# A change to a kernel

A Trainium2 kernel in raw Bass. Each change is traced through the code before it is run; then its result is given, and at the end why.

## The inputs

From the reference program:

~~~python
D_MODEL = 2048
BATCH = 1
SEQ = 256
DEPTH = 1
HEAD_DIM = 128
N_HEADS = D_MODEL // HEAD_DIM
N_FOX_HEADS = N_HEADS // 2
N_NSA_HEADS = N_HEADS - N_FOX_HEADS
NSA_GROUP = 4
NSA_KV_HEADS = N_NSA_HEADS // NSA_GROUP
D_MIX = (N_FOX_HEADS + N_NSA_HEADS) * HEAD_DIM
CMP_BLOCK = 32
CMP_STRIDE = 16
SLC_BLOCK = 64
SLC_TOPK = 16
WINDOW = 512
Q_BLOCK = 128
D_FF = -(-8 * D_MODEL // (3 * 256)) * 256
RMS_EPS = 1e-6
NEG_INF = -1e30
FORCE_SCORE = 1e9
FOX_W = N_FOX_HEADS * HEAD_DIM
NSA_W = N_NSA_HEADS * HEAD_DIM
KV_W = NSA_KV_HEADS * HEAD_DIM
IN_SPLITS = (FOX_W, FOX_W, FOX_W, N_FOX_HEADS, NSA_W, KV_W, KV_W, KV_W, KV_W, KV_W, KV_W, 3 * N_NSA_HEADS)
IN_WIDTH = sum(IN_SPLITS)
N_ATTN_HEADS = 8
ATTN_WIDTH = N_ATTN_HEADS * HEAD_DIM
N_CONV_GROUPS = 8
CONV_CH = N_CONV_GROUPS * HEAD_DIM
MIX_WIDTH = ATTN_WIDTH + CONV_CH
IN_COLS = 3 * ATTN_WIDTH + 2 * CONV_CH
CONV_K = 31
MOBA_BLOCK = 256
MOBA_TOPK = 3
Q_CHUNK = 128
N_MOD = 6
LN_EPS = 1e-5
NEG_INF_2 = -1e30
def setup_inputs(seed=0):
    out = dict(first_inputs(seed))
    for name, value in second_inputs(seed + 1).items():
        if name != "x":
            out[name + "_2"] = value
    return out
def setup_inputs(seed=0):
    import zlib
    import numpy as np
    out = dict(_drawn_inputs(seed))
    spreads = {}
    factors = {'attn_norm': 4.545,
     'fox_q_norm': 8.0,
     'fox_k_norm': 8.0,
     'nsa_q_norm': 8.0,
     'cmp_k_norm': 8.0,
     'slc_k_norm': 8.0,
     'win_k_norm': 8.0,
     'cmp_pos_k': 28.553,
     'cmp_pos_v': 7.786,
     'ffn_norm': 3.858,
     'mix_pre_g_2': 8.0,
     'mix_post_g_2': 181.127,
     'conv_b_2': 57.04,
     'conv_ln_g_2': 171.843,
     'conv_ln_b_2': 179.377,
     'ffn_pre_g_2': 182.105,
     'ffn_post_g_2': 200.0}
    for name, (base, spread) in spreads.items():
        noise = np.random.default_rng([zlib.crc32(name.encode()), seed]).standard_normal(out[name].shape)
        drawn = base * np.exp(spread * noise) if base else spread * noise
        out[name] = __import__('jax').numpy.asarray(drawn.astype(out[name].dtype))
    for name, factor in factors.items():
        out[name] = (out[name] * factor).astype(out[name].dtype)
    return out
~~~

## The kernel

This version passes the check below. Parts that the changes do not touch are left out, as marked.

~~~python
def build_two_blocks(nc, io, out):
    import concourse.bass as bass
    from concourse import mybir
    from contextlib import ExitStack
    F32, F32R = mybir.dt.float32, mybir.dt.float32r
    ACT = mybir.ActivationFunctionType
    ALU = mybir.AluOpType
    AX = mybir.AxisListType
    P = 128
    T, D = io["x"].shape[1], io["x"].shape[2]
    TT = T // P
    KD = D // P
    FF = io["w_gate"].shape[2]
    HD = io["fox_q_norm"].shape[1]
    FOX_H = io["fox_forget_bias"].shape[1]
    NSA_H, NSA_G = 8, 2
    HPG = NSA_H // NSA_G
    CW = 512
# ... lines 19 to 23 left out
    CMP_STRIDE, CMP_BLOCK = 16, io["cmp_pos_k"].shape[1]
# ... lines 25 to 27 left out
    BIG = 1e30
# ... lines 29 to 54 left out
    IN1 = [(0, ("normed", "fq", 0)), (CW, ("normed", "fq", 4)), (2 * CW, ("normed", "fk", 0)),
# ... lines 56 to 59 left out
    S_IN1 = []
# ... lines 61 to 65 left out
    SMALL_OUT = 5
# ... lines 67 to 92 left out
    def ffn(tag, dst, ada_list, f):
# ... lines 94 to 98 left out
        for g, n in enumerate(groups):
# ... lines 100 to 127 left out
            while j < n:
# ... lines 129 to 132 left out
                if trips > 1:
                    body, _ = pair(j, trips, nxt)
                    steps.append(dict(loop=trips, body=body))
                else:
                    body, _ = pair(j, 1, nxt)
# ... lines 138 to 194 left out
    def note(steps, last):
        for s in steps:
            for trip in range(s.get("loop", 1)):
                for c in s.get("body", [s]):
                    p = c["prev"]
                    C = c["C"] + 2 * trip
# ... lines 201 to 209 left out
    READ, n_free = {}, [0, 0]
# ... lines 211 to 217 left out
    JOBS = []
    for h in range(FOX_H):
        JOBS.append(dict(q="fq", k="fk", v="fv", h=h, kv=h, o=h, chunk=h, first=True, last=True, gate=None,
                         table="mask", decay=True, cmp=False))
# ... lines 222 to 227 left out
        JOBS.append(dict(q="mq", k="mk", v="mv", h=h, kv=h, o=N_OUT_1 + h, chunk=h, first=True, last=True,
                         gate=None, table="mask2", decay=False, cmp=False))
    top = ExitStack()
    with top:
        def sb(name, shape, dt=F32, scope=None, side=None):
            kw = {"side": side} if side else {}
            return (scope or top).enter_context(nc.sbuf_tensor(name, shape, dt, **kw))
        def sem(name):
            return top.enter_context(nc.semaphore(name))
# ... lines 237 to 242 left out
        ysb = sb("ysb", [P, TT, CW])
        zsb = sb("zsb", [P, TT, CW])
        ident = sb("ident", [P, P])
# ... lines 246 to 294 left out
        A = ExitStack()
        heads = {n: sb(n, [P, k, T], F32, A) for n, k in
                 (("fq", FOX_H), ("fk", FOX_H), ("nq", NSA_H), ("kc", NSA_G), ("vc", NSA_G), ("ks", NSA_G),
                  ("kw", NSA_G))}
        vals = {n: sb(n, [P, TT, k, HD], F32, A) for n, k in (("fv", FOX_H), ("vs", NSA_G), ("vw", NSA_G))}
# ... lines 300 to 314 stand in the diff
        kc_ss = sb("kc_ss", [64, 3], F32, A)
        kcmpT = sb("kcmpT", [P, 64], F32, A)
        vcmp = sb("vcmp", [P, NSA_G, HD], F32, A)
        cmp_min = sb("cmp_min", [P, TT * NSA_H], F32, A)
        cmp_sum = sb("cmp_sum", [P, TT * NSA_H], F32, A)
        row_min1 = sb("row_min1", [P, 2, TT], F32, A)
        row_sum1 = sb("row_sum1", [P, 2, TT], F32, A)
        row_inv1 = sb("row_inv1", [P, 2, TT], F32, A)
        A.close()
# ... lines 324 to 346 left out
        bank = [top.enter_context(nc.psum_tensor(f"bank{i}", [P, CW], F32)) for i in range(8)]
# ... lines 348 to 350 left out
        MISC = [bank[6], bank[7]]
        raw_loaded = [sem(f"raw_loaded{i}") for i in range(RAW_SLOTS)]
        hi_done, lo_done, parts_used = sem("hi_done"), sem("lo_done"), sem("parts_used")
        acc_free = [sem("acc_free0"), sem("acc_free1")]
        params_loaded, small_loaded = sem("params_loaded"), sem("small_loaded")
        x_loaded = [sem(f"x_loaded{t}") for t in range(TT)]
        tables_made = sem("tables_made")
        cols_turned, cols_ready = sem("cols_turned"), sem("cols_ready")
        c_ready = sem("c_ready")
        ss_act, ms_ready, std_ready, rstd_ready = (sem("ss_act"), sem("ms_ready"), sem("std_ready"),
                                                   sem("rstd_ready"))
        xn_ready_a, xn_ready_d, xn_turned, full_ready = (sem("xn_ready_a"), sem("xn_ready_d"), sem("xn_turned"),
                                                         sem("full_ready"))
        y_gated, small_folded = sem("y_gated"), sem("small_folded")
        act_hi_done, act_lo_done = sem("act_hi_done"), sem("act_lo_done")
        ws_split_hi, ws_split, small_mm, small_out = (sem("ws_split_hi"), sem("ws_split"), sem("small_mm"),
                                                      sem("small_out"))
        head_sq, head_std_ready = sem("head_sq"), sem("head_std_ready")
        turned, turn_out_a, turn_out_d = sem("turned"), sem("turn_out_a"), sem("turn_out_d")
        glu_sig, glu_ready = sem("glu_sig"), sem("glu_ready")
        sig_ready, h_ready, h_turned = sem("sig_ready"), sem("h_ready"), sem("h_turned")
        mid_hi_done, mid_lo_done = sem("mid_hi_done"), sem("mid_lo_done")
        ada_loaded = [sem("ada_loaded0"), sem("ada_loaded1")]
        ada_bias_loaded, ada_used, ada_summed, ada_out = (sem("ada_bias_loaded"), sem("ada_used"),
                                                          sem("ada_summed"), sem("ada_out"))
        gate_loaded = sem("gate_loaded")
# ... lines 377 to 383 stand in the diff
        scored, reduced, exped, scaled, p_turned, p_out, pv_done = (
            sem("scored"), sem("reduced"), sem("exped"), sem("scaled"), sem("p_turned"), sem("p_out"),
            sem("pv_done"))
        o_hi, o_lo = sem("o_hi"), sem("o_lo")
        uT_zero, conv_pool, conv_dve = sem("uT_zero"), sem("conv_pool"), sem("conv_dve")
        ln_sum, ln_d, ln_sq, ln_var, ln_std, ln_y, ln_silu, ln_hi, ln_lo = (
            sem("ln_sum"), sem("ln_d"), sem("ln_sq"), sem("ln_var"), sem("ln_std"), sem("ln_y"), sem("ln_silu"),
            sem("ln_hi"), sem("ln_lo"))
        x_updated, out_stored = sem("x_updated"), sem("out_stored")
        chain_d, chain_a, chain_p = sem("chain_d"), sem("chain_a"), sem("chain_p")
        READ_SEM = {"gate": sig_ready, "up": h_ready, "glu": glu_sig, ("free", 0): acc_free[0],
                    ("free", 1): acc_free[1]}
        def wait_read(eng, C, r=None):
            key, value = READ[C]
            eng.wait_ge(READ_SEM[key], at(value, r, 2))
# ... lines 399 to 410 left out
        def keep(eng, prev, t, put, done):
# ... lines 412 to 422 left out
            elif kind == "plain":
                g = -SCALE if prev[1] == "mq" else 1.0
                put(heads[prev[1]][:, prev[2]:prev[2] + HPC, cols_t], v(0, 4), g).then_inc(done, 1)
            else:
                k = HPC if kind == "normed" else NSA_G
# ... lines 428 to 433 stand in the diff
            for s in steps:
                if "loop" in s:
                    with eng.Fori(0, s["loop"]) as r:
                        for c in s["body"]:
                            do(c, r)
# ... lines 439 to 441 left out
        def _(sp):
# ... lines 443 to 460 left out
            def ada_load(c, r, i):
                a = c["ada"]
                unit = a["A"] + i
# ... lines 464 to 469 left out
                if a["half"] == 0 and i == 0:
                    if unit < 2:
                        sp.wait_ge(tables_made, 2)
                    sp.dma_start(ada_bias[0:1, :], io["ada_b_2"][0:1, bass.ds(n0, CW)]).then_inc(ada_bias_loaded, 16)
            def load(c, r):
                for u in range(c["nu"]):
# ... lines 476 to 479 left out
                    if R == 0:
                        sp.dma_start(w_small[:, :, 0:FOX_H], W["w_in"][:, :, o_ff:o_ff + FOX_H]).then_inc(small_loaded, 16)
                        sp.dma_start(w_small[:, :, FOX_H:N_SMALL], W["w_in"][:, :, o_gt:o_gt + 3 * NSA_H]).then_inc(
# ... lines 483 to 486 left out
                    ada_at = ADA_LATE if c is S_OUT2[0] else ADA_AT
# ... lines 488 to 491 left out
            run(S_IN1, sp, load)
# ... lines 493 to 499 left out
            c0 = S_OUT1[0]
            for u in range(RAW_SLOTS):
                slot_free(c0["R"] + u, None, 0)
                sp.dma_start(raw[:, (c0["R"] + u) % RAW_SLOTS],
                             W["w_out"][:, KPU * u:KPU * u + KPU, 0:CW]).then_inc(
                    raw_loaded[(c0["R"] + u) % RAW_SLOTS], 16)
            def load_out1(c, r):
                if c is c0:
# ... lines 508 to 537 left out
        def _(pool):
            n = [0]
            def link(ins):
                n[0] += 1
                ins.then_inc(chain_p, 1)
                pool.wait_ge(chain_p, n[0])
            for i, val in enumerate((1e-6, 1e-5, 1.0, 0.0)):
                link(pool.memset(consts[:, i:i + 1], val))
            link(pool.memset(ident[:, :], 0.0))
            link(pool.affine_select(out=ident[:, :], in_=ident[:, :], pattern=[[-1, P]],
                                    compare_op=ALU.not_equal, fill=1.0, base=0, channel_multiplier=1))
# ... lines 549 to 556 stand in the diff
            link(pool.iota(dist[:, :], pattern=[[-1, T]], base=P, channel_multiplier=1,
                           allow_small_or_imprecise_dtypes=True))
            for h in range(NSA_H):
                slope = 2.0 ** (-8.0 * (h + 1) / NSA_H)
                link(pool.tensor_scalar(alibi[:, h, :], dist[:, :], slope, None, ALU.mult))
                link(pool.tensor_tensor(alibi[:, h, :], alibi[:, h, :], mask[:, :], ALU.add))
            pat = [[P, TT], [0, NSA_H], [-CMP_STRIDE, 32]]
            base = -(CMP_BLOCK - 1)
            link(pool.iota(cmp_tab[:, :, :, :], pattern=pat, base=base, channel_multiplier=1,
                           allow_small_or_imprecise_dtypes=True))
            for h in range(NSA_H):
                slope = 2.0 ** (-8.0 * (h + 1) / NSA_H)
                link(pool.tensor_scalar(cmp_tab[:, :, h, :], cmp_tab[:, :, h, :], slope, None, ALU.mult))
            link(pool.affine_select(out=cmp_tab[:, :, :, :], in_=cmp_tab[:, :, :, :], pattern=pat,
                                    compare_op=ALU.is_ge, fill=BIG, base=base, channel_multiplier=1))
            pool.memset(ada_bias[:, :], 0.0)
            link(pool.memset(cmp_ok[:, :, :], 1.0))
            link(pool.affine_select(out=cmp_ok[:, :, :], in_=cmp_ok[:, :, :], pattern=[pat[0], pat[2]],
                                    compare_op=ALU.is_ge, fill=0.0, base=base, channel_multiplier=1))
            pool.memset(vcmp[:, :, :], 0.0).then_inc(tables_made, 1)
# ... lines 577 to 582 left out
            link(pool.affine_select(out=mask2[:, :], in_=mask2[:, :], pattern=[[-1, T]], compare_op=ALU.is_ge,
                                    fill=BIG, base=P, channel_multiplier=1))
# ... lines 585 to 588 left out
            for k in range(CONV_K):
                for g in CONV_POOL:
# ... lines 591 to 593 left out
                    if k == 0:
                        ins = pool.tensor_scalar(convT[:, g, t0:], src, wk, cols[:, 86 + g:87 + g], ALU.mult, ALU.add)
                        link(ins)
                    else:
                        link(pool.tensor_scalar(conv_tmp[:, 0, t0:], src, wk, None, ALU.mult))
# ... lines 599 to 604 left out
        def _(pe):
            pe.wait_ge(tables_made, 1)
            pe.wait_ge(params_loaded, 16 * N_PARAM)
            pe.transpose(MISC[0][:, 0:110], rows0[0:110, :], ident[0:110, 0:110])
            pe.transpose(MISC[0][:, 128:192], rows1[:, :], ident[0:64, 0:64])
            for g in range(CONV_G):
                ins = pe.transpose(MISC[1][:, 32 * g:32 * g + CONV_K], conv_rows[:, g * P:(g + 1) * P],
                                   ident[0:CONV_K, 0:CONV_K])
# ... lines 613 to 645 left out
            def small_fold():
                pe.wait_ge(small_folded, 1)
                for t in range(TT):
                    for part in range(2):
                        ins = pe.matmul(MISC[0][:, t * N_SMALL:(t + 1) * N_SMALL],
                                        ysb[0:2 * N_SMALL, 0, t * P:(t + 1) * P],
                                        ident[0:2 * N_SMALL, part * N_SMALL:(part + 1) * N_SMALL],
                                        start=(part == 0), stop=(part == 1))
                ins.then_inc(small_mm, 1)
            def consume(prev, C, r):
                if prev is None or prev[0] in ("value", "keep_a", "add", "gate"):
                    return
                if prev[0] == "up":
# ... lines 659 to 662 left out
                    for t in range(TT):
                        for c in range(HPC):
                            ins = pe.transpose(TURN[t][:, c * P:(c + 1) * P], zsb[:, t, c * P:(c + 1) * P], ident[:, :])
# ... lines 666 to 676 left out
                for t in range(TT):
                    for c in range(k):
                        ins = pe.transpose(TURN[t][:, c * P:(c + 1) * P], ysb[:, t, c * P:(c + 1) * P], ident[:, :])
                ins.then_inc(turned, 1)
            def gemm(c, r, before=lambda u: None, after=lambda u: None):
# ... lines 682 to 684 left out
                for u in range(nu):
# ... lines 686 to 706 left out
                            ins = pe.matmul(A_[t][:, :], l_, w_hi[:, s, kk, :], start=False,
                                            stop=(k == KPU * nu - 1))
                    ins.then_inc(parts_used, 1)
                    after(u)
                    if u == min(4, nu - 3):
# ... lines 712 to 724 stand in the diff
                        if a["blk"] >= 1:
                            pe.wait_ge(ada_out, at(a["blk"], r, 1))
                        if a["kind"] == "col":
                            for j in range(4):
                                ins = pe.matmul(MISC[0][:, j:j + 1], ada_acc[:, j * P:(j + 1) * P], ones[:, 0:1],
                                                start=True, stop=True)
                        else:
                            ins = pe.matmul(MISC[0][:, :], ones[:, :], ada_acc[:, :], start=True, stop=True)
                        ins.then_inc(ada_summed, 1)
            def attend(j0, j1, cost, prob, probT, hook=lambda i: None):
                def scores(j):
                    b, s = JOBS[j], bank[j % 2]
                    if j - j0 >= 2:
                        pe.wait_ge(reduced, 2 * (j - 1))
                    q, k = heads[b["q"]], heads[b["k"]]
                    for t, c0, n in ((0, 0, P), (1, P, T)):
                        ins = pe.matmul(s[:, c0:c0 + n], q[:, b["h"], t * P:(t + 1) * P], k[:, b["kv"], 0:n],
# ... lines 742 to 751 stand in the diff
                    if j - j0 >= 2:
                        pe.wait_ge(p_out, j - 1)
                    for c in range(3):
                        ins = pe.transpose(bank[2 + j % 2][:, c * P:(c + 1) * P], prob[:, j % 2, c * P:(c + 1) * P],
                                           ident[:, :])
                    ins.then_inc(p_turned, 1)
                def values(j):
                    b = JOBS[j]
                    o = bank[4 + b["o"] % 2]
                    pe.wait_ge(p_out, j + 1)
                    if b["first"] and j > j0 and b["o"] - JOBS[j0]["o"] >= 2:
# ... lines 763 to 773 left out
                for i in range(j0, j1 + 3):
                    if i < j1:
                        scores(i)
                    if j0 + 2 <= i < j1 + 2:
                        turn(i - 2)
                    if i >= j0 + 3:
                        values(i - 3)
                    hook(i)
            first_gemm(S_IN1[0], 0)
            run(S_IN1[1:], pe, gemm)
# ... lines 784 to 790 stand in the diff
                if i in (-1, 0):
                    kind, blk = i + 1, (blk_k, blk_v)[i + 1]
                    pe.wait_ge(blk_zero, kind + 1)
                    pe.wait_ge(blk_ready, kind + 1)
                    for j in range(4):
                        R = R_CMP + 4 * kind + j
                        pe.wait_ge(raw_loaded[R % RAW_SLOTS], 16 * (R // RAW_SLOTS + 1))
                        w = raw[:, R % RAW_SLOTS].rearrange("p a n -> p (a n)")
                        for l in range(8):
                            ins = pe.matmul(MISC[kind][0:64, 0:HD], blk[:, 8 * j + l, :], w[:, l * HD:(l + 1) * HD],
                                            start=(j + l == 0), stop=(j == 3 and l == 7))
                        ins.then_inc(cmp_used, 1)
                if i == 1:
                    pe.wait_ge(kc_n, 1)
                    pe.transpose(MISC[0][:, T:T + 64], kcn[:, :], ident[0:64, 0:64]).then_inc(kc_turned, 1)
                if i == 3:
                    pe.wait_ge(kc_ready, 1)
                    pe.wait_ge(vc_ready, 1)
                    for h in range(NSA_H):
                        for t in range(TT):
                            g = h // HPG
                            c0 = (t * NSA_H + h) * 32
                            ins = pe.matmul(MISC[1][:, c0:c0 + 32], heads["nq"][:, h, t * P:(t + 1) * P],
                                            kcmpT[:, 32 * g:32 * g + 32], start=True, stop=True)
                    ins.then_inc(cmp_scored, 1)
                if i == 8:
                    pe.wait_ge(cmp_p, 1)
                    for hh in range(2):
                        for t in range(TT):
                            src = cmp_prob[:, t * NSA_H + hh * 4:t * NSA_H + hh * 4 + 4, :].rearrange(
                                "p h n -> p (h n)")
                            ins = pe.transpose(MISC[0][:, (hh * TT + t) * P:(hh * TT + t + 1) * P], src, ident[:, :])
# ... lines 823 to 835 left out
            def layer_norm(i):
                if i == N_JOB1 + 2:
                    pe.wait_ge(conv_pool, 1)
                    pe.wait_ge(conv_dve, len(early) + len(late))
                    for g in range(CONV_G):
                        ins = pe.matmul(MISC[0][:, 0:T], ones[:, :], convT[:, g, :], start=(g == 0),
                                        stop=(g == CONV_G - 1))
                    ins.then_inc(ln_sum, 1)
                if i == N_JOB1 + 5:
                    pe.wait_ge(ln_sq, 1)
                    for g in range(CONV_G):
                        ins = pe.matmul(MISC[1][:, 0:T], ones[:, :], conv_sq[:, g, :], start=(g == 0),
# ... lines 848 to 854 left out
        def _(act):
            chain = [0]
            def link(ins):
                chain[0] += 1
                ins.then_inc(chain_a, 1)
                act.wait_ge(chain_a, chain[0])
            n_sq = [0]
            def square(i, t, q, src):
                act.activation(ysb[:, 0, :], src, ACT.Square, accum_out=sq_sum[:, i, t, q:q + 1]).then_inc(ss_act, 1)
# ... lines 864 to 895 left out
            def pre(prev, C, r):
# ... lines 897 to 900 left out
                if kind == "gate":
# ... lines 902 to 904 left out
                    for t in range(TT):
                        ins = act.activation(ysb[:, t, :], A_[t][:, :], ACT.Silu).then_inc(sig_ready, 1)
                elif kind == "add" and prev[4] is not None:
                    _, dst, n, how, i = prev
# ... lines 909 to 931 left out
                elif kind == "plain":
                    i = TURNS.index(prev)
                    if i >= 1:
                        act.wait_ge(turned, i)
# ... lines 936 to 953 left out
            def post(prev, C, r):
# ... lines 955 to 966 left out
                act.wait_ge(turned, i + 1)
                keep(act, prev, 0, lambda o, s, g: act.activation(o, s, ACT.Copy, scale=g), turn_out_a)
            def split(c, r, before=lambda u: None, units=None):
                for u in units or range(c["nu"]):
# ... lines 971 to 982 left out
                    if c is S_IN1[SMALL_OUT + 1] and u == 6:
                        act.wait_ge(lf_d, 1)
                        link(act.activation(lf[:, 2], lf[:, 1], ACT.Exp, scale=-1.0))
                        act.activation(lf[:, 3], lf[:, 2], ACT.Ln, bias=consts[:, 2:3]).then_inc(lf_a, 1)
                        act.activation(gate_e[:, :, :], small[:, :, FOX_H:], ACT.Exp, scale=-1.0).then_inc(gate_exp, 1)
# ... lines 988 to 1014 left out
            act.wait_ge(tables_made, 1)
# ... lines 1016 to 1094 left out
        def _(dve):
            chain = [0]
            def link(ins):
                chain[0] += 1
                ins.then_inc(chain_d, 1)
                dve.wait_ge(chain_d, chain[0])
# ... lines 1101 to 1106 left out
            def rows(i, i_stat):
# ... lines 1108 to 1110 left out
                dve.tensor_scalar(ysb[:, i % 2, KPU * P:2 * KPU * P], x_res[:, 1, j * KPU * P:(j + 1) * KPU * P],
                                  rstd[:, i_stat, 1:2], None, ALU.mult).then_inc(xn_ready_d, 1)
            def first_split(c, n, i_stat):
# ... lines 1114 to 1130 left out
                def after(u):
                    low(n * NU + u, u)
                    if n == 0 and u == 1:
                        dve.wait_ge(ws_split_hi, 1)
                        dve.tensor_tensor(ws[:, :, 1, :], w_small[:, :, :], ws[:, :, 0, :].bitcast(F32),
                                          ALU.subtract).then_inc(ws_split, 1)
# ... lines 1137 to 1139 left out
            def low(i, j):
                dve.wait_ge(full_ready, i + 1)
                dve.wait_ge(act_hi_done, i + 1)
                dve.tensor_tensor(act_lo[:, KPU * j:KPU * j + KPU, :].rearrange("p k t -> p (k t)"), zsb[:, i % 2, :],
                                  act_hi[:, KPU * j:KPU * j + KPU, :].bitcast(F32).rearrange("p k t -> p (k t)"),
                                  ALU.subtract).then_inc(act_lo_done, 1)
            def pre(prev, C, r):
# ... lines 1147 to 1150 left out
                if kind == "up":
# ... lines 1152 to 1155 left out
                    for t in range(TT):
                        dve.tensor_tensor(zsb[:, t, :], A_[t][:, :], ysb[:, t, :], ALU.mult).then_inc(h_ready, 1)
                    return
                if kind == "add":
                    _, dst, n, how, i = prev
# ... lines 1161 to 1173 left out
                    if how == "gated_sum":
                        for t in range(TT):
                            dve.wait_ge(ss_act, squares(i) + TT * n + t + 1)
                            o = d[:, t, cols_n]
                            dve.tensor_tensor(o, o, gate_row2[:, cols_n], ALU.mult).then_inc(y_gated, 1)
                    return
                if kind in ("normed", "kv"):
# ... lines 1181 to 1185 left out
                    if i >= 1:
                        dve.wait_ge(turned, i)
# ... lines 1188 to 1194 left out
                elif kind == "glu":
                    i = TURNS.index(prev)
                    dve.wait_ge(turned, i)
                    for t in range(TT):
                        dve.wait_ge(glu_sig, 2 * prev[1] + t + 1)
                        dve.tensor_tensor(ysb[:, t, :], zsb[:, t, :], a_keep[:, t, :], ALU.mult).then_inc(glu_ready, 1)
            def post(prev, C, r):
                if prev is None or prev[0] in ("value", "keep_a", "add", "gate"):
                    return
                if prev[0] == "up":
                    q = prev[1]
                    k0 = at(prev[2], r, 4)
                    for t in range(TT):
                        dve.wait_ge(mid_hi_done, at(2 * q + t + 1, r, 2))
                        dve.tensor_tensor(mid_lo[:, bass.ds(k0, 4), t * P:(t + 1) * P],
                                          TURN[t][:, :].rearrange("p (k t) -> p k t", t=P),
                                          mid_hi[:, bass.ds(k0, 4), t * P:(t + 1) * P].bitcast(F32),
                                          ALU.subtract).then_inc(mid_lo_done, 1)
                    return
                dve.wait_ge(turned, TURNS.index(prev) + 1)
# ... lines 1215 to 1231 left out
            def ada_step(c, r, i):
# ... lines 1233 to 1235 left out
                for kk in range(KPU):
# ... lines 1237 to 1239 left out
                    if k == 0:
# ... lines 1241 to 1243 left out
                        ins = dve.scalar_tensor_tensor(ada_acc[:, :], w, cc, ada_bias[:, :], ALU.mult, ALU.add)
                    else:
                        dve.wait_ge(ada_used, at(2 * unit + kk, r, 16))
                        ins = dve.scalar_tensor_tensor(ada_acc[:, :], w, cc, ada_acc[:, :], ALU.mult, ALU.add)
                    ins.then_inc(ada_used, 1)
            def ada_keep(a, r):
                dve.wait_ge(ada_summed, at(a["blk"] + 1, r, 1))
                if a["kind"] == "col":
                    j0 = a["dst"]
                    dve.tensor_copy(mod_cols[:, bass.ds(at(j0, r, 4), 4)], MISC[0][:, 0:4]).then_inc(ada_out, 1)
                else:
                    row = gate_row1 if a["kind"] == "row" else gate_row2
                    o = row[:, bass.ds(at(a["dst"], r, CW), CW)]
                    dve.tensor_tensor(o, MISC[0][:, :], o, ALU.mult).then_inc(ada_out, 1)
            def split(c, r, before=lambda u: None, after=lambda u: None, units=None):
                nu = c["nu"]
                conv = list(c.get("conv", []))
                for u in units or range(nu):
# ... lines 1262 to 1266 left out
                    dve.tensor_tensor(w_lo[:, U % SPLIT_SLOTS].rearrange("p k n -> p (k n)"),
                                      raw[:, R % RAW_SLOTS].rearrange("p k n -> p (k n)"),
                                      w_hi[:, U % SPLIT_SLOTS].bitcast(F32).rearrange("p k n -> p (k n)"),
                                      ALU.subtract).then_inc(lo_done, 1)
                    after(u)
                    for _ in range(-(-len(conv) // (nu - u))):
# ... lines 1273 to 1276 left out
                    if u == 2 and c is S_OUT1[2]:
# ... lines 1278 to 1280 left out
                    if c is S_IN1[SMALL_OUT + 1] and u == 3:
                        dve.wait_ge(small_mm, 2)
                        dve.tensor_copy(small[:, :, :].rearrange("p t n -> p (t n)"),
                                        MISC[0][:, 0:TT * N_SMALL]).then_inc(small_out, 1)
                    if u == 3:
                        pre(c["prev"], c["C"], r)
                    if c is S_IN1[SMALL_OUT] and u == 3:
                        dve.wait_ge(small_mm, 1)
                        dve.tensor_copy(ysb[0:2 * N_SMALL, 0, 0:T], MISC[0][0:2 * N_SMALL, 0:T]).then_inc(
                            small_folded, 1)
                    if c is S_IN1[SMALL_OUT + 1] and u == 3:
                        dve.wait_ge(small_out, 1)
                        link(dve.tensor_tensor(lf[:, 0], small[:, :, 0:FOX_H],
                                               forget_bias[:, :].unsqueeze(1).to_broadcast([P, TT, FOX_H]), ALU.add))
                        dve.scalar_tensor_tensor(lf[:, 1], lf[:, 0], -1.0, lf[:, 0], ALU.mult, ALU.max).then_inc(lf_d, 1)
# ... lines 1296 to 1309 stand in the diff
                    ada_step(c, r, 3)
                post(c["prev"], c["C"], r)
# ... lines 1312 to 1317 stand in the diff
                        b = JOBS[i]
                        tab = {"mask": lambda: mask[:, :], "mask2": lambda: mask2[:, :],
                               "alibi": lambda: alibi[:, b["h"], :]}[b["table"]]()
                        dve.wait_ge(scored, i + 1)
                        if i - j0 >= 2:
                            dve.wait_ge(exped, 2 * (i - 1))
                        for t, c0, n in ((0, 0, P), (1, P, T)):
# ... lines 1325 to 1330 stand in the diff
                        dve.wait_ge(exped, 2 * j + 2)
                        link(dve.reciprocal(row_inv[:, j % 2, :], row_sum[:, j % 2, :]))
                        if b["gate"] is not None:
                            link(dve.tensor_tensor(row_inv[:, j % 2, :], row_inv[:, j % 2, :],
                                                   gates[:, :, b["gate"]], ALU.mult))
                        for t, c0, n in ((0, 0, P), (1, P, T)):
                            dve.tensor_scalar(prob[:, j % 2, c0:c0 + n], prob[:, j % 2, c0:c0 + n],
                                              row_inv[:, j % 2, t:t + 1], None, ALU.mult).then_inc(scaled, 1)
                    if i >= j0 + 4 and JOBS[i - 4]["last"]:
                        b = JOBS[i - 4]
                        dve.wait_ge(o_hi, b["o"] + 1)
                        dve.tensor_tensor(mid_lo[:, b["chunk"], :], bank[4 + b["o"] % 2][:, 0:T],
                                          mid_hi[:, b["chunk"], :].bitcast(F32), ALU.subtract).then_inc(o_lo, 1)
                    hook(i)
            def gated_add(i_stat, base):
                for t in range(TT):
                    for q in range(D // CW):
                        cols_q = slice(q * CW, (q + 1) * CW)
                        dve.scalar_tensor_tensor(x_res[:, t, cols_q], y_acc[:, t, cols_q], rstd[:, i_stat, t:t + 1],
                                                 x_res[:, t, cols_q], ALU.mult, ALU.add).then_inc(x_updated, 1)
                dve.wait_ge(x_updated, base + TT * (D // CW))
            dve.wait_ge(x_loaded[1], 16)
            for q in range(D // CW):
                x_q = x_res[:, 1, q * CW:(q + 1) * CW]
                link(dve.tensor_tensor_reduce(zsb[:, 1, :], x_q, x_q, 1.0, 0.0, ALU.mult, ALU.add,
# ... lines 1356 to 1359 left out
            dve.tensor_copy(cols[:, 0:110], MISC[0][:, 0:110]).then_inc(cols_ready, 1)
            dve.tensor_copy(pos_cols[:, :], MISC[0][:, 128:192])
            dve.tensor_copy(conv_w_cols[:, :, 0:CONV_K],
                            MISC[1][:, 0:32 * CONV_G].rearrange("p (g k) -> p g k", k=32)[:, :, 0:CONV_K]).then_inc(
                cols_ready, 1)
            dve.wait_ge(cols_ready, 2)
            dve.tensor_scalar(q_gain[:, 0:1], cols[:, 80:81], -SCALE, None, ALU.mult)
            dve.tensor_scalar(q_gain[:, 1:2], cols[:, 82:83], -SCALE, None, ALU.mult)
            link(dve.tensor_copy(norm_scale[:, 0:2, :].rearrange("p n k -> p (n k)"), cols[:, 0:2 * KD]))
            dve.wait_ge(tables_made, 1)
            first_split(S_IN1[0], 0, 0)
            run(S_IN1[1:], dve, split)
            dve.wait_ge(parts_used, U_CMP)
            dve.wait_ge(gates_ready, 1)
            def compressed(i):
                if i in (-2, -1):
                    kind, blk, src = ((0, blk_k, "kc"), (1, blk_v, "vc"))[i + 2]
                    for g in range(NSA_G):
                        for j in range(2):
# ... lines 1379 to 1381 left out
                            ins = dve.tensor_tensor(blk[:, 16 * j:16 * j + 16, 32 * g:32 * g + N_CMP], tok,
                                                    pc.unsqueeze(2).to_broadcast([P, 16, N_CMP]), ALU.add)
                    ins.then_inc(blk_ready, 1)
                early_split(S_OUT1[0], i, N_JOB1)
                if i == 0:
                    dve.wait_ge(kc_std, 1)
                    link(dve.reciprocal(kc_ss[:, 2:3], kc_ss[:, 1:2]))
                    dve.tensor_scalar(kcn[:, :], MISC[0][0:64, 0:HD], kc_ss[:, 2:3], None, ALU.mult).then_inc(kc_n, 1)
                if i == 2:
                    dve.wait_ge(cmp_used, 8)
                    dve.wait_ge(tables_made, 2)
                    for q in range(4):
                        for g in range(NSA_G):
                            ins = dve.tensor_copy(vcmp[32 * q:32 * q + 16, g, :], MISC[1][32 * g:32 * g + 16, 0:HD])
                    ins.then_inc(vc_ready, 1)
                    dve.wait_ge(kc_turned, 1)
                    dve.tensor_scalar(kcmpT[:, :], MISC[0][:, T:T + 64], cols[:, 83:84], None, ALU.mult).then_inc(
                        kc_ready, 1)
                if i == 4:
                    dve.wait_ge(cmp_scored, 1)
                    link(dve.tensor_tensor(cmp_cost[:, :, :].rearrange("p h n -> p (h n)"), MISC[1][:, :],
                                           cmp_tab[:, :, :, :].rearrange("p t h n -> p (t h n)"), ALU.add))
                    link(dve.tensor_reduce(cmp_min[:, :], cmp_cost[:, :, :], AX.X, ALU.min))
                    dve.tensor_tensor(cmp_cost[:, :, :], cmp_cost[:, :, :],
                                      cmp_min[:, :].unsqueeze(2).to_broadcast([P, TT * NSA_H, 32]),
                                      ALU.subtract).then_inc(cmp_shift, 1)
                if i == 6:
                    dve.wait_ge(cmp_exp, 1)
                    probs4 = cmp_prob[:, :, :].rearrange("p (t h) n -> p t h n", t=TT)
                    link(dve.tensor_tensor(probs4, probs4,
                                           cmp_ok[:, :, :].unsqueeze(2).to_broadcast([P, TT, NSA_H, 32]), ALU.mult))
                    link(dve.tensor_reduce(cmp_sum[:, :], cmp_prob[:, :, :], AX.X, ALU.add))
                    link(dve.tensor_scalar(cmp_sum[:, :], cmp_sum[:, :], 1e-30, None, ALU.max))
                    link(dve.reciprocal(cmp_min[:, :], cmp_sum[:, :]))
                    link(dve.tensor_tensor(cmp_min[:, :].rearrange("p (t h) -> p t h", t=TT),
                                           cmp_min[:, :].rearrange("p (t h) -> p t h", t=TT),
                                           gates[:, :, :].rearrange("p t (h b) -> p t h b", b=3)[:, :, :, 0], ALU.mult))
# ... lines 1419 to 1424 stand in the diff
            dve.wait_ge(c_ready, 1)
            split(S_OUT1[0], None, units=range(EARLY, NU))
            run(S_OUT1[1:], dve, split)
            def last_add(prev, C, U, kept=None):
                dve.wait_ge(parts_used, U)
# ... lines 1430 to 1441 left out
            for i in range(2):
                sh, sc = 2 * i * KD, (2 * i + 1) * KD
                dve.tensor_copy(norm_shift[:, 2 + i, :], mod_cols[:, sh:sh + KD])
                link(dve.scalar_tensor_tensor(norm_scale[:, 2 + i, :], mod_cols[:, sc:sc + KD], 1.0,
                                              cols[:, (2 + i) * KD:(3 + i) * KD], ALU.add, ALU.mult))
# ... lines 1447 to 1452 left out
            def layer_norm(i):
                if i == N_JOB1 + 3:
                    dve.wait_ge(ln_sum, 1)
                    link(dve.tensor_scalar(conv_mu[:, :], MISC[0][:, 0:T], 1.0 / CONV_CH, None, ALU.mult))
                    dve.tensor_tensor(convT[:, :, :], convT[:, :, :],
                                      conv_mu[:, :].unsqueeze(1).to_broadcast([P, CONV_G, T]),
                                      ALU.subtract).then_inc(ln_d, 1)
                early_split(S_OUT2[0], i, len(JOBS))
                if i == len(JOBS) + 1:
                    dve.wait_ge(ln_std, 1)
                    dve.reciprocal(conv_rs[:, :], conv_rs[:, :]).then_inc(ln_d, 1)
                if i == len(JOBS) + 3:
                    dve.wait_ge(ln_d, 2)
                    for half in range(2):
                        part = convT[:, half * CONV_G // 2:(half + 1) * CONV_G // 2, :]
                        dve.tensor_tensor(part, part, conv_rs[:, :].unsqueeze(1).to_broadcast([P, CONV_G // 2, T]),
                                          ALU.mult).then_inc(ln_y, 1)
            def conv_lo(u):
                if u in (EARLY + 1, EARLY + 3):
# ... lines 1472 to 1474 left out
                    dve.tensor_tensor(mid_lo[:, CONV_G + k0:CONV_G + k1, :], convT[:, k0:k1, :],
                                      mid_hi[:, CONV_G + k0:CONV_G + k1, :].bitcast(F32), ALU.subtract).then_inc(
                        ln_lo, 1)
            attend(N_JOB1, len(JOBS), cost2, prob2, row_min2, row_sum2, row_inv2, layer_norm)
# ... lines 1479 to 1496 left out
def kernel(**inputs):
# ... lines 1498 to 1503 left out
    for name in INPUTS:
        a = np.ascontiguousarray(inputs[name])
        arrays[f"in_{name}"] = a
        io[name] = nc.dram_tensor(f"in_{name}", a.shape, mybir.dt.from_np(a.dtype), kind="ExternalInput").ap()
# ... lines 1508 to 1512 left out
~~~

## The check

Each version is built for the chip and then run in the instruction-level simulator with its race detector on. The run must end, and the outputs must be finite and agree with the reference within bounds. A version can fail by a data race, a semaphore race, a deadlock, NaN or inf, wrong values, a read of memory that it has not written, or a refusal by the build. The simulator fills memory that was never written with NaN and refuses most reads of bytes that still belong to an earlier tile.

## Change 1, to the kernel above

~~~diff
--- before.py
+++ after.py
@@ -300,15 +300,14 @@
         ws = sb("ws", [P, KD, 2, N_SMALL], F32R, A)
         small = sb("small", [P, TT, N_SMALL], F32, A)
         forget_bias = sb("forget_bias", [P, FOX_H], F32, A)
-        upper = sb("upper", [P, T], F32, A)
+        upper = sb("upper", [P, P], F32, A)
+        after_key = sb("after_key", [P, T], F32, A)
         mask = sb("mask", [P, T], F32, A)
         dist = sb("dist", [P, T], F32, A)
         alibi = sb("alibi", [P, NSA_H, T], F32, A)
         cmp_tab = sb("cmp_tab", [P, TT, NSA_H, 32], F32, A)
         cmp_ok = sb("cmp_ok", [P, TT, 32], F32, A)
         lf = sb("lf", [P, 6, TT, FOX_H], F32, A)
-        decay = sb("decay", [FOX_H, T], F32, A)
-        minus_eye = sb("minus_eye", [FOX_H, FOX_H], F32, A)
         gates = sb("gates", [P, TT, 3 * NSA_H], F32, A)
         gate_e = sb("gate_e", [P, TT, 3 * NSA_H], F32, A)
         kcn = sb("kcn", [64, HD], F32, A)
@@ -377,7 +376,7 @@
         blk_zero, blk_ready, cmp_used = sem("blk_zero"), sem("blk_ready"), sem("cmp_used")
         kc_std, kc_n, kc_turned, kc_ready, vc_ready = (sem("kc_std"), sem("kc_n"), sem("kc_turned"),
                                                        sem("kc_ready"), sem("vc_ready"))
-        lf_a, lf_d, lf_cum, decay_ready = sem("lf_a"), sem("lf_d"), sem("lf_cum"), sem("decay_ready")
+        lf_a, lf_d, span_ready = sem("lf_a"), sem("lf_d"), sem("span_ready")
         gate_exp, gates_ready = sem("gate_exp"), sem("gates_ready")
         cmp_scored, cmp_shift, cmp_exp, cmp_p, cmp_pT, cmp_pT_out = (
             sem("cmp_scored"), sem("cmp_shift"), sem("cmp_exp"), sem("cmp_p"), sem("cmp_pT"), sem("cmp_pT_out"))
@@ -428,6 +427,8 @@
                 gain = {"fq": q_gain[:, 0:1], "fk": cols[:, 81:82], "nq": q_gain[:, 1:2],
                         "ks": cols[:, 84:85], "kw": cols[:, 85:86]}[prev[1]]
                 put(heads[prev[1]][:, prev[2]:prev[2] + k, cols_t], v(0, k), gain).then_inc(done, 1)
+        def span_of(j):
+            return ysb[:, j % 2, 0:T].rearrange("p (t q) -> p t q", q=P)
         def squares(i):
             return i * TT * (D // CW) - (D // CW if i else 0)
         def run(steps, eng, do):
@@ -549,8 +550,11 @@
             link(pool.memset(ones[:, :], 1.0))
             pool.memset(norm_shift[:, 0:2, :], 0.0).then_inc(tables_made, 1)
             link(pool.memset(upper[:, :], 1.0))
-            link(pool.affine_select(out=upper[:, :], in_=upper[:, :], pattern=[[1, T]], compare_op=ALU.is_ge,
+            link(pool.affine_select(out=upper[:, :], in_=upper[:, :], pattern=[[1, P]], compare_op=ALU.is_ge,
                                     fill=0.0, base=0, channel_multiplier=-1))
+            link(pool.memset(after_key[:, :], 1.0))
+            link(pool.affine_select(out=after_key[:, P:T], in_=after_key[:, P:T], pattern=[[-1, P]],
+                                    compare_op=ALU.is_ge, fill=0.0, base=-1, channel_multiplier=1))
             link(pool.memset(mask[:, :], 0.0))
             link(pool.affine_select(out=mask[:, :], in_=mask[:, :], pattern=[[-1, T]], compare_op=ALU.is_ge,
                                     fill=BIG, base=P, channel_multiplier=1))
@@ -712,13 +716,6 @@
                         consume(c["prev"], C, r)
                     if c is S_IN1[SMALL_OUT] and u == 6:
                         small_fold()
-                    if c is S_IN1[SMALL_OUT + 2] and u == 3:
-                        pe.wait_ge(lf_d, 2)
-                        pe.wait_ge(tables_made, 2)
-                        o = MISC[0][0:FOX_H, 0:T]
-                        pe.matmul(o, lf[:, 5, 0, :], upper[:, :], start=True, stop=False)
-                        pe.matmul(MISC[0][0:FOX_H, P:T], lf[:, 5, 1, :], upper[:, 0:P], start=False,
-                                  stop=True).then_inc(lf_cum, 1)
                     a = c["ada"]
                     if a and a["half"] == 1 and u == 5:
                         pe.wait_ge(ada_used, at(2 * (a["A"] + 4), r, 16))
@@ -742,10 +739,12 @@
                                         start=True, stop=not b["decay"])
                         if b["decay"]:
                             h = b["h"]
-                            pe.matmul(s[:, c0:c0 + n], decay[:, t * P:(t + 1) * P],
-                                      minus_eye[:, h:h + 1].to_broadcast([FOX_H, n]), start=False, stop=False)
-                            ins = pe.matmul(s[:, c0:c0 + n], ident[0:FOX_H, h:h + 1].to_broadcast([FOX_H, P]),
-                                            decay[:, 0:n], start=False, stop=True)
+                            pe.wait_ge(span_ready, j + 1)
+                            if t == 1:
+                                pe.matmul(s[:, c0:c0 + P], lf[:, 5, 0, h:h + 1].to_broadcast([P, P]),
+                                          after_key[:, P:T], start=False, stop=False)
+                            ins = pe.matmul(s[:, c0:c0 + n], span_of(j)[:, t, :], after_key[:, T - n:T], start=False,
+                                            stop=True)
                     ins.then_inc(scored, 1)
                 def turn(j):
                     pe.wait_ge(scaled, 2 * j + 2)
@@ -784,7 +783,6 @@
             consume(LAST1, C_IN1, None)
             wait_read(pe, C_IN1 - 2)
             wait_read(pe, C_IN1 - 1)
-            pe.wait_ge(decay_ready, 1)
             pe.wait_ge(turn_out_a, len(IN1) - 2)
             pe.wait_ge(turn_out_d, len(IN1) - 2)
             def compressed(i):
@@ -1296,14 +1294,10 @@
                         link(dve.tensor_scalar(lf[:, 4], lf[:, 0], 0.0, None, ALU.min))
                     if c is S_IN1[SMALL_OUT + 2] and u == 1:
                         dve.wait_ge(lf_a, 1)
-                        dve.tensor_tensor(lf[:, 5], lf[:, 4], lf[:, 3], ALU.subtract).then_inc(lf_d, 1)
+                        dve.tensor_tensor(lf[:, 5], lf[:, 3], lf[:, 4], ALU.subtract).then_inc(lf_d, 1)
                         dve.wait_ge(gate_exp, 1)
                         link(dve.tensor_scalar(gate_e[:, :, :], gate_e[:, :, :], 1.0, None, ALU.add))
                         dve.reciprocal(gates[:, :, :], gate_e[:, :, :]).then_inc(gates_ready, 1)
-                        dve.tensor_scalar(minus_eye[:, :], ident[0:FOX_H, 0:FOX_H], -1.0, None, ALU.mult)
-                    if c is S_IN1[SMALL_OUT + 2] and u == 6:
-                        dve.wait_ge(lf_cum, 1)
-                        dve.tensor_copy(decay[:, :], MISC[0][0:FOX_H, 0:T]).then_inc(decay_ready, 1)
                 if u < nu - 1:
                     return
                 if c["ada"] and nu < 7:
@@ -1312,6 +1306,11 @@
             def early_split(c, i, j1):
                 if j1 - 2 <= i < j1 - 2 + EARLY:
                     split(c, None, units=[i - (j1 - 2)])
+            def spans(j):
+                h = JOBS[j]["h"]
+                for t in range(TT):
+                    ins = dve.tensor_scalar(span_of(j)[:, t, :], upper[:, :], lf[:, 5, t, h:h + 1], None, ALU.mult)
+                ins.then_inc(span_ready, 1)
             def attend(j0, j1, cost, prob, row_min, row_sum, row_inv, hook=lambda i: None):
                 for i in range(j0, j1 + 4):
                     if i < j1:
@@ -1325,6 +1324,8 @@
                             dve.tensor_tensor_reduce(cost[:, i % 2, c0:c0 + n], bank[i % 2][:, c0:c0 + n],
                                                      tab[:, T - n:T], 1.0, 3.0e38, ALU.add, ALU.min,
                                                      row_min[:, i % 2, t:t + 1]).then_inc(reduced, 1)
+                        if i + 2 < j1 and JOBS[i + 2]["decay"]:
+                            spans(i + 2)
                     if j0 < i <= j1:
                         j = i - 1
                         b = JOBS[j]
@@ -1419,6 +1420,11 @@
                     dve.tensor_tensor(cmp_prob[:, :, :], cmp_prob[:, :, :],
                                       cmp_min[:, :].unsqueeze(2).to_broadcast([P, TT * NSA_H, 32]),
                                       ALU.mult).then_inc(cmp_p, 1)
+            dve.wait_ge(lf_d, 2)
+            dve.wait_ge(tables_made, 2)
+            dve.wait_ge(turned, len([c for _, c in IN1 if c[0] != "value"]))
+            spans(0)
+            spans(1)
             compressed(-2)
             compressed(-1)
             attend(0, N_JOB1, cost1, prob1, row_min1, row_sum1, row_inv1, compressed)
~~~

### Trace

1. Hunks in order.
 - Allocation: `upper` [P,T] becomes [P,P], `after_key` [P,T] is new, and `decay` and `minus_eye` go.
 - Semaphores: `lf_cum` and `decay_ready` go; `span_ready` is new.
 - `span_of(j)`: a view of `ysb[:, j % 2, 0:T]` as [P, 2, 128].
 - Pool: `upper` is narrowed and `after_key` is filled.
 - PE gemm: the cumulative matmul into `MISC[0]` goes, with its waits `lf_d` 2 and `tables_made` 2.
 - PE scores: the decay term is rebuilt, on banks 0 and 1.
 - PE: the `decay_ready` wait before attention goes.
 - DVE split: `lf[:, 5]` changes sign; `minus_eye` and the `decay` copy go.
 - DVE: `spans(j)` is defined, called in `attend` for i+2, and called for 0 and 1 before attention behind three waits.

2. Space. The bytes per partition in scope A change by -512 (`upper`), +1024 (`after_key`), -1024 (`decay`) and -32 (`minus_eye`). The total shrinks by 544, so nothing overflows. Later tensors may reuse A's addresses after `A.close()`; those lines and the waits of their writers are left out.

3. Is the algebra the same? Before, `lf[:, 5]` was min(x,0) - ln(1+exp(-|x|)), the log of the forget gate. The old cost term was -D_q + D_k, the negated sum of log gates over positions l with k < l <= q. Now `lf[:, 3] - lf[:, 4]` is the negated log gate, so the term must be its plain sum over the same l. `upper[l, q]` is kept where q - l >= 0 (`pattern=[[1, P]]`, `channel_multiplier=-1`). `after_key[l, P + k]` is kept where l - k - 1 >= 0, and its first 128 columns stay 1.
 - t = 0: n = 128, and `after_key[:, T - n:T]` is columns 128..255, so the sum runs over l <= q and l > k. Correct.
 - t = 1, keys 128..255: these use columns 128..255 with tile 1's span. Correct.
 - t = 1, keys 0..127: ones times the span give all l <= q in tile 1. The extra matmul adds `lf[:, 5, 0, h]` over l > k in tile 0, the same for each query because the stationary operand is broadcast. It lands in `s[:, c0:c0 + P]`, exactly those keys.
 The signs and the ranges agree. `lf[:, 5]` has no other printed reader.

4. PSUM accumulation. For t = 0 the QK matmul with `start=True` opens columns 0..127 and the span matmul closes them. Then t = 1 opens columns 128..383. The Trainium skill's PSUM page says a first matmul clears written bits over the whole bank and leaves the data. Could that spoil t = 0? Its group has already ended, and no later matmul of this job accumulates there. The partial matmul on columns 128..255 finds bits set by the QK matmul and adds; the last one covers 128..383 and adds too. The widths 128 and 256 fit one bank.

5. Operands. All are F32 in SBUF with K = 128 partitions. `lf[:, 5, 0, h:h+1].to_broadcast([P, P])` is a zero-step stationary operand, the same form as the removed `ident[...]` broadcast. `span_of(j)[:, t, :]` is 128 contiguous columns. On DVE the tensor scalar is [P,1] F32, which the engine takes. `spans` sits before `attend` in the DVE function and `span_of` in the enclosing scope, so the names resolve.

6. Table ordering. `upper` and `after_key` are written after the first increment of `tables_made`, so 1 would not suffice. Each pool write goes through `link`, which waits on `chain_p`, and the second increment is on the later `pool.memset(vcmp...)`. DVE executes `dve.wait_ge(tables_made, 2)` before `spans(0)`. PE reads `after_key` only after `span_ready`, which DVE raises behind that wait. `after_key[:, 0:P]` is filled by the full memset, so no column is left unwritten.

7. `lf[:, 5]`: `lf_d` gets 1 from the `ALU.max` instruction and 2 from the subtraction. `dve.wait_ge(lf_d, 2)` guards DVE's scalar read, and PE's direct read follows `span_ready`.

8. Does the new use of `ysb` meet older readers? PE's transposes of `ysb` in `consume` end with an increment of `turned`. The wait is for the number of non-"value" entries of `IN1`; PE's `turn_out_a` wait uses `len(IN1) - 2`, so the counts match if two entries are values (`fv` fills 8 heads at 4 per step). `small_fold` reads `ysb` in the earlier step `SMALL_OUT`, ahead on PE. PE reaches its last `turned` in gemm, before any `span_ready` wait, so this new DVE wait cannot close a cycle with spans.

9. Slot reuse in attention. `spans(0)` and `spans(1)` set `span_ready` to 1 and 2; PE job 0 needs 1, job 1 needs 2.
 - i = 0: DVE passes `scored` >= 1, on PE's last matmul of job 0, reduces, then writes slot 0 for job 2, giving 3. The TensorE page says matmuls complete in program order, so both slot-0 reads are over.
 - i = 3: after `scored` >= 4, job 5 takes slot 1, giving 6.
 - i = 5: job 7 takes slot 1, giving 8. At i = 6, `JOBS[8]["decay"]` should be false, as only the 8 fox jobs are first in the list (the NSA lines are left out); attention 2's jobs print `decay=False`.
 The increment is on the second tile's instruction of a FIFO engine, the form `blk_ready` has.

10. Deadlock? PE's `scores(i+2)` needs `spans(i+2)`, issued in DVE iteration i right after its reductions. Before it PE does `turn(i-1)`, needing `scaled` 2i, also from DVE iteration i. DVE iteration i needs `scored` i+1 and `exped` 2(i-1), from work issued earlier. DVE does not wait on job i+2 there. The chain runs forward only.

11. Removed waits. PE's `tables_made` 2 also covered `mask` and `alibi` indirectly through `lf_cum`; DVE, which reads them, now waits for 2 directly. `decay_ready` ordered PE after DVE's reading of `MISC[0]`; that reading has gone, and the printed compressed matmul into `MISC[0]` waits on `blk_ready`, issued by DVE after the `small` copy. The head and bank waits (`wait_read`, `turn_out_a`, `turn_out_d`) stay. No printed line waits on a deleted semaphore.

12. Who else writes `ysb` during jobs 0..7? `square` in ACT writes slot 0, but its printed form belongs to the row norms. ACT's attention lines, including the scratch output behind `kc_std`, are left out, so this cannot be settled from the print. Printed DVE hooks do not write it.

13. No fault follows from the printed lines. The riskiest new access is the overwrite of `ysb[:, j % 2]` for job i+2, closed by `dve.wait_ge(scored, i + 1)`; entry into that buffer is closed by the `turned` wait. What remains is unseen ACT scratch and overlay ordering. The forecast is a pass.

Verdict before the run: it passes the check (chance of passing: 80 in 100).

### Result

The version passed the check. It also gave the right result on a Trainium2 chip.

## Why change 1 passed

A near version failed with a data race:

~~~text
RaceCondition: Single-core race (core 0)
READ(upper) without proper synchronization with prior op WRITE(upper) which is Pool instruction #15, but this READ is only synchronized with Pool instructions through #13.
Prior Instruction I-2398 :  PL TensorScalarAffineSelect wait:S[chain_p]>=8 out=[dt.float32@upper_set:[[128, 128], [1, 128]]] in=[R[Pool_zero], dt.float32@upper_set:[[128, 128], [1, 128]]] base=0 pattern=[[1, 128]] channel_multiplier=-1 compare_op=AluOpType.is_ge fill_value=nan  update:S[chain_p]++1
[cut]
~~~

From that version to this one:

~~~diff
--- before.py
+++ after.py
@@ -1422,4 +1422,5 @@
                                       ALU.mult).then_inc(cmp_p, 1)
             dve.wait_ge(lf_d, 2)
+            dve.wait_ge(tables_made, 2)
             dve.wait_ge(turned, len([c for _, c in IN1 if c[0] != "value"]))
             spans(0)
~~~

The easiest place to break is the first read of `upper`. Pool writes it after `pool.memset(norm_shift[:, 0:2, :], 0.0).then_inc(tables_made, 1)`, so DVE's earlier `dve.wait_ge(tables_made, 1)` does not cover it. The second increment comes later, on `pool.memset(vcmp[:, :, :], 0.0)`, after the linked writes of `upper` and `after_key`. The added `dve.wait_ge(tables_made, 2)` before `spans(0)` therefore orders both; PE's reads of `after_key` inherit this through `span_ready`.

The near version differs only in that line. Its message names the `affine_select` on `upper` as Pool #15 and the read as synchronized only through #13. The reading instruction is cut. Likely it is the `tensor_scalar` in `spans(0)`, and #13 is likely the `norm_shift` memset that raises `tables_made` to 1. That `lf_d` reached 2 says nothing about Pool.

Before the change, PE read `upper` behind `pe.wait_ge(tables_made, 2)`, and DVE inherited that order through `lf_cum`. Both were removed, so DVE needs its own wait. The rule, that engines are ordered only by semaphores, is from the Trainium skill's architecture page; the message confirms it here. This version gave the right result on the chip; the near version on a chip: not run.

The trace in hindsight. Step 6 decided it: it placed both table writes after the first increment and found the wait for 2 before `spans(0)`. Step 11 rightly added that the removed wait had also covered `mask` and `alibi`.

In step 6, "Each pool write goes through `link`" is false as worded: the memsets of `norm_shift`, `ada_bias` and `vcmp` do not; the printed writes of `upper` and `after_key` do.

In step 10, "DVE iteration i needs `scored` i+1 and `exped` 2(i-1)" leaves out `dve.wait_ge(exped, 2 * j + 2)`, which is 2i for j = i-1, and the `o_hi` wait.

Step 8's count of two value entries, step 9's `JOBS[8]` and step 12's ACT scratch rested on left-out lines; the pass shows no race there in that run.

To carry over. When a change moves the first read of a table to another engine and deletes the matmul whose wait ordered it, check that the new reader waits for the increment that follows the table's last write, or inherits such a wait through another engine's increment, and does not rely on an earlier increment of the same semaphore.
